# A change to a kernel

A Trainium2 kernel in Tile for eight cores. Each change is traced through the code before it is run; then its result is given, and at the end why.

## The inputs

From the reference program:

~~~python
D_MODEL = 1024
BATCH = 1
SEQ = 256
DEPTH = 2
N_MIXERS = 2
A_HEADS = 8
A_HEAD_DIM = D_MODEL // A_HEADS
MOBA_BLOCK = 256
MOBA_TOPK = 3
MOBA_QCHUNK = 64
R_HEADS = 4
R_QK_DIM = D_MODEL // R_HEADS
R_V_DIM = 2 * D_MODEL // R_HEADS
R_CHUNK = 128
D_FF = 4 * D_MODEL
ROPE_THETA = 10000.0
EPS = 1e-6
NEG = -1e30
N_A = (DEPTH + 1) // 2
N_R = DEPTH // 2
kernel_name = "moba_retention_hybrid_trunk"
_drawn_inputs = setup_float32
def setup_float32(seed: int = 0) -> dict:
    key = jax.random.key(0)
    ks = jax.random.split(key, 12)
    f32 = jnp.float32
    D = D_MODEL
    return {
        "x": jax.random.normal(ks[0], (BATCH, SEQ, D), f32),
        "norm_mix_g": 1.0 + 0.05 * jax.random.normal(ks[1], (DEPTH, D), f32),
        "norm_mlp_g": 1.0 + 0.05 * jax.random.normal(ks[2], (DEPTH, D), f32),
        "a_w_qkv": jax.random.normal(ks[3], (N_A, D, 3 * D), f32) * D ** -0.5,
        "a_q_gain": 1.0 + 0.05 * jax.random.normal(ks[4], (N_A, A_HEAD_DIM), f32),
        "a_k_gain": 1.0 + 0.05 * jax.random.normal(ks[5], (N_A, A_HEAD_DIM), f32),
        "a_w_o": jax.random.normal(ks[6], (N_A, D, D), f32) * D ** -0.5,
        "r_w_in": jax.random.normal(ks[7], (N_R, D, 6 * D), f32) * D ** -0.5,
        "r_w_out": jax.random.normal(ks[8], (N_R, 2 * D, D), f32) * (2 * D) ** -0.5,
        "mlp_w1": jax.random.normal(ks[9], (DEPTH, D, D_FF), f32) * D ** -0.5,
        "mlp_w2": jax.random.normal(ks[10], (DEPTH, D_FF, D), f32) * D_FF ** -0.5,
    }
def setup_float32(seed=0):
    import zlib
    import numpy as np
    out = dict(_drawn_inputs(seed))
    spreads = {}
    factors = {'a_q_gain': 4.726, 'a_k_gain': 4.112}
    for name, (base, spread) in spreads.items():
        noise = np.random.default_rng([zlib.crc32(name.encode()), seed]).standard_normal(out[name].shape)
        drawn = base * np.exp(spread * noise) if base else spread * noise
        out[name] = __import__('jax').numpy.asarray(drawn.astype(out[name].dtype))
    for name, factor in factors.items():
        out[name] = (out[name] * factor).astype(out[name].dtype)
    return out
def setup_inputs():
    return {k: jnp.asarray(v).astype(jnp.bfloat16) for k, v in setup_float32(0).items()}
~~~

## The kernel

This version passes the check below.

~~~python
import numpy as np
import ml_dtypes
import concourse.bass as bass
from concourse.libnrt import PhysicalAddress
from concourse.replica_groups import get_dma_mask_from_physical, get_hbm_peer, logical_to_physical_core_id
from concourse import mybir
F32 = mybir.dt.float32
BF = mybir.dt.bfloat16
ALU = mybir.AluOpType
ACT = mybir.ActivationFunctionType
AX = mybir.AxisListType
P = 128
C8 = ("core_a", "core_b", "hbm")
EPS = 1e-6
THETA = 10000.0
def input_shard_spec():
    return {
        "norm_mlp_g": (None, C8),
        "a_w_o": (None, None, C8),
        "r_w_out": (None, C8, None),
        "mlp_w1": (None, None, C8),
        "mlp_w2": (None, C8, None),
    }
def _tables():
    pos = np.arange(256, dtype=np.float64)
    inv = THETA ** (-np.arange(64, dtype=np.float64) / 64)
    ang = (pos[:, None] * inv[None, :]).reshape(2, P, 64).transpose(1, 0, 2)
    rope_a = np.stack([np.cos(ang), np.sin(ang)], 2)
    inv = THETA ** (-np.arange(128, dtype=np.float64) / 128)
    ang = inv[:, None] * pos[None, :]
    rope_r = np.stack([np.cos(ang), np.sin(ang)], 1)
    s = np.arange(P)[:, None]
    t = np.arange(256)[None, :]
    dec = []
    for core in range(8):
        lg = np.log1p(-(2.0 ** (-5.0 - core // 2)))
        d = np.where(t >= s, np.exp(lg * np.maximum(t - s, 0)), 0.0) / 16.0
        dec.append(d)
    dec = np.concatenate(dec, 0)
    f = lambda a: np.ascontiguousarray(a, dtype=np.float32)
    return f(rope_a), f(rope_r), f(dec)
def kernel(tc, ins, outs):
    nc = tc.nc
    out = outs[0]
    V, S, G, T, SP = nc.vector, nc.scalar, nc.gpsimd, nc.tensor, nc.sync
    rope_a_np, rope_r_np, dec_np = _tables()
    d_rope_a = nc.inline_tensor(rope_a_np, name="rope_a")
    d_rope_r = nc.inline_tensor(rope_r_np, name="rope_r")
    d_dec = nc.inline_tensor(dec_np, name="decay")
    ET = mybir.EngineType
    TT = (0, 1)
    with (
        tc.sbuf_pool(name="sb", bufs=1) as sb,
        tc.psum_pool(name="ps", bufs=1) as ps,
        tc.manual_schedule(engines={ET.PE, ET.DVE, ET.Activation, ET.Pool, ET.SP}),
    ):
        def tile(shape, dt, name):
            return sb.tile(shape, dt, name=name)
        _n = [0]
        def psum(shape, dt=F32):
            _n[0] += 1
            return ps.tile(shape, dt, name=f"ps{_n[0]}", tag="b", bufs=7)
        xt = [tile([P, 1024], BF, f"xt{t}") for t in TT]
        gin = tile([8, P], BF, "gin")
        grow = tile([P, 256], BF, "grow")
        gow = tile([4, P], BF, "gow")
        wqkv = tile([P, 3, 8, P], BF, "wqkv")
        rope_a = [tile([P, 2, 64], F32, f"rope_a{t}") for t in TT]
        x0 = tile([P, 2, P], BF, "x0")
        wo = tile([P, 8, P], BF, "wo")
        w1 = [tile([P, 8, 512], BF, f"w1_{i}") for i in range(2)]
        w2 = [tile([P, 4, 1024], BF, f"w2_{i}") for i in range(2)]
        win = tile([P, 8, 768], BF, "win")
        wout = tile([P, 2, 1024], BF, "wout")
        rope_r = tile([P, 2, 256], F32, "rope_r")
        dec = tile([P, 256], F32, "dec")
        V.memset(grow[:], 0.0)
        load = SP.dma_start
        S.dma_start(out=xt[0][:], in_=ins["x"][0, 0:P, :])
        S.dma_start(out=gin[:], in_=ins["norm_mix_g"][0].rearrange("(k c) -> k c", c=P))
        S.dma_start(out=grow[0:1, P:256], in_=ins["a_k_gain"][0:1, :])
        S.preload_act_table_set("natural_log_exp_and_others")
        G.dma_start(out=rope_a[0][:], in_=d_rope_a[:, 0, :, :])
        G.dma_start(out=grow[0:1, 0:P], in_=ins["a_q_gain"][0:1, :])
        pid = SP.partition_id()
        ident_t = tile([P, P], BF, "ident")
        G.memset(ident_t[:], 0.0)
        G.affine_select(ident_t[:], ident_t[:], [[-1, P]], ALU.not_equal, 1.0, base=0, channel_multiplier=1)
        def load_w(j):
            load(
                out=wqkv[:, j],
                in_=ins["a_w_qkv"][0, :, bass.ds(pid * P + j * 1024, P)].rearrange("(k p) c -> p k c", p=P),
            )
        load_w(1)
        load_w(0)
        load(out=rope_a[1][:], in_=d_rope_a[:, 1, :, :])
        load(out=xt[1][:], in_=ins["x"][0, P : 2 * P, :])
        load_w(2)
        wz = tile([P, 512], BF, "wz")
        V.memset(wz[:], 0.0)
        pwarm = ps.tile([P, 512], F32, name="pwarm", tag="d", bufs=1)
        def warm(n, cols=512):
            for _ in range(n):
                T.matmul(pwarm[:, 0:cols], lhsT=wz[:, 0:P], rhs=wz[:, 0:cols], start=True, stop=True)
        mhalf1 = tile([P, 1], F32, "mhalf1")
        V.memset(mhalf1[:], -0.5)
        eps_c = tile([P, 1], F32, "eps_c")
        V.memset(eps_c[:], EPS)
        lnd_c = tile([P, 1], F32, "lnd_c")
        V.memset(lnd_c[:], float(-0.5 * np.log(128.0)))
        ones_c = tile([P, 1], BF, "ones_c")
        V.memset(ones_c[:], 1.0)
        one_r = tile([P, 2, P], BF, "one_r")
        V.memset(one_r[:, 0, :], 1.0)
        V.memset(one_r[:, 1, :], -1.0)
        V.memset(gow[:], 0.0)
        ones_b = tile([P, P], BF, "ones_b")
        G.memset(ones_b[:], 1.0)
        one8 = tile([P, 8], F32, "one8")
        V.memset(one8[:], 1.0)
        mask_t = tile([P, P], BF, "maskb")
        id32 = tile([P, P], F32, "id32")
        G.memset(mask_t[:], 0.0)
        G.affine_select(mask_t[:], mask_t[:], [[-1, P]], ALU.is_ge, -1e30, base=0, channel_multiplier=1)
        G.tensor_copy(id32[:], ident_t[:])
        ident, maskb = ident_t[:], mask_t[:]
        SYNC = mybir.DependencyInfo(mybir.DependencyClass.Sync, mybir.DependencyReason.DATA)
        def after(point, items):
            for dst, src in items:
                i = load(out=dst, in_=src)
                if point is not None:
                    tc.add_manual_dep(i.ins, point.ins.name, SYNC, reason="release")
        def chunks(dst, src, step):
            return [(dst[:, a : a + step], src[:, a : a + step]) for a in range(0, dst.shape[1], step)]
        L_w1 = [chunks(w1[i], ins["mlp_w1"][i].rearrange("(k p) f -> p k f", p=P), 1) for i in range(2)]
        def halves(dst, src):
            return [
                (dst[:, k, h * 512 : (h + 1) * 512], src[:, k, h * 512 : (h + 1) * 512])
                for k in range(dst.shape[1])
                for h in range(2)
            ]
        L_w2 = [halves(w2[i], ins["mlp_w2"][i].rearrange("(k p) f -> p k f", p=P)) for i in range(2)]
        wi = ins["r_w_in"][0]
        L_win = []
        mine_off = (pid % 2) * 1024 + (pid // 2) * 256
        for j, off in enumerate([mine_off, pid * 256 + 2048, pid * 256 + 4096]):
            L_win.append(
                [
                    (
                        win[:, k : k + 2, j * 256 : (j + 1) * 256],
                        wi[k * P : (k + 2) * P, bass.ds(off, 256)].rearrange("(k p) c -> p k c", p=P),
                    )
                    for k in (0, 2, 4, 6)
                ]
            )
        L_rope = [(rope_r[:], d_rope_r[:, :, :])]
        L_dec = [(dec[:], d_dec[bass.ds(pid * P, P), :])]
        L_wout = halves(wout, ins["r_w_out"][0].rearrange("(k p) f -> p k f", p=P))
        L_wo = chunks(wo, ins["a_w_o"][0].rearrange("(k p) c -> p k c", p=P), 4)
        L_gow = [
            (gow[0:2, :], ins["norm_mlp_g"][:, :]),
            (gow[2:3, :], ins["norm_mix_g"][1:2, bass.ds(pid * P, P)]),
            (x0[:], ins["x"][0, :, bass.ds(pid * P, P)].rearrange("(t p) c -> p t c", p=P)),
        ]
        after(None, L_gow + L_wo + L_w1[0][0:6])
        og = [tile([P, 2, 8, 64], BF, f"og{t}") for t in TT]
        xg = [[tile([P, 8, P] if i == 1 else [P, 2, 8, 64], BF, f"xg{i}{t}") for t in TT] for i in range(3)]
        U2 = [slice(0, 64), slice(64, 128)]
        rg = [[tile([P, 8, P], BF, f"rg{i}{t}") for t in TT] for i in range(3)]
        sg = [[tile([P, 8], F32, f"sg{i}{t}") for t in TT] for i in range(3)]
        yg = [tile([P, 8], F32, f"yg{t}") for t in TT]
        fg = [tile([P, 8, P], BF, "fg0")]
        rh = [tile([P, 8, 64], BF, f"rh{h}") for h in range(2)]
        fh = [tile([P, 8, 64], BF, f"fh{h}") for h in range(2)]
        xo = tile([P, 2, 64], F32, "xo")
        rg[2].pop()
        qk = [tile([P, 2, 2, P], BF, f"qk{t}") for t in TT]
        recv = og + sum(xg, []) + sum(rg, []) + sum(sg, []) + yg + fg[0:1] + rh + qk + fh + [xo]
        with tc.collective(
            replica_groups=[list(range(8))], shared_outs=[b[:] for b in recv], sems=len(recv) + 3 + 8
        ) as cc:
            sem = {id(b): cc.sems[i] for i, b in enumerate(recv)}
            def gather(dst, src):
                pat = "R p f -> S p R f" if len(dst.shape) == 3 else "R p f -> S p (R f)"
                n = cc.remote_dma_broadcast_einops(dst[:], src, remote_sem=sem[id(dst)], repeat=pat)
                cc.wait_inc(sem[id(dst)], n, acquire=[dst[:]])
            sem_u = {id(b): cc.sems[len(recv) + 3 + i] for i, b in enumerate(og + sum(xg, []))}
            def gather_u(dst, u, src):
                m = (sem if u == 0 else sem_u)[id(dst)]
                d = dst[:, u] if len(dst.shape) == 4 else dst[:, :, U2[u]]
                n = cc.remote_dma_broadcast_einops(d, src, remote_sem=m, repeat="R p f -> S p R f")
                cc.wait_inc(m, n, acquire=[d])
            def a2a(dst, src):
                n = cc.remote_dma_broadcast_einops(
                    dst[:], src, remote_sem=sem[id(dst)], rearrange="R p S f -> S p R f"
                )
                cc.wait_inc(sem[id(dst)], n, acquire=[dst[:]])
            def pair_exchange(t, src):
                m, done = sem[id(qk[t])], cc.sems[len(recv) + t]
                for arm in tc.SwitchCoreId([ET.Pool], n=128):
                    peer = get_hbm_peer(arm.pa)
                    dst = qk[t][:, arm.logical % 2]
                    cc.remote_dma_fused(
                        [
                            bass.RemoteDMATransfer(
                                dma_engine_mask=peer.peer_dma_mask,
                                src=src,
                                dsts=[
                                    bass.Dst(dst, rid=arm.pa.rid, pnc=arm.pa.pnc, write_sem=m.sem),
                                    bass.Dst(dst, rid=peer.peer_routing_id, pnc=peer.peer_pid, write_sem=m.sem),
                                ],
                            )
                        ],
                        local_sem=done,
                    )
                cc.wait_inc(m, 2 * 16, acquire=[qk[t][:]])
                cc.wait_inc(done, 16, acquire_for_writing=[src])
            def spread(src):
                m, done = sem[id(xo)], cc.sems[len(recv) + 2]
                for arm in tc.SwitchCoreId([ET.Pool], n=512):
                    rank = arm.logical % 8
                    chip = [
                        PhysicalAddress.from_phys(
                            logical_to_physical_core_id(arm.logical - rank + r, arm.node_id_4), node_id=arm.node_id_4
                        )
                        for r in range(8)
                    ]
                    masks = [[get_dma_mask_from_physical(a.phys, b.phys) for b in chip] for a in chip]
                    for c in range(2):
                        r = 2 * (rank % 4) + c
                        cc.remote_dma(
                            xo[:, rank // 4], src[:, 64 * c : 64 * c + 64], remote_sem=m,
                            pid=chip[r].pnc, routing_id=chip[r].rid, dma_engine_mask=masks[rank][r], local_sem=done,
                        )
                    sent = sum(bin(masks[rank][2 * (rank % 4) + c]).count("1") for c in range(2))
                    got = sum(bin(masks[o][rank]).count("1") for o in (rank // 2, 4 + rank // 2))
                    cc.wait_inc(m, got, acquire=[xo[:]])
                    cc.wait_inc(done, sent, acquire_for_writing=[src])
            gb = tile([P, 2, 2, P], F32, "gb")
            ctab = tile([P, 2, 2, P], F32, "ctab")
            stab = tile([P, 2, 2, P], F32, "stab")
            def gain_rows():
                pg = psum([P, 2, 2, P])
                g2 = grow[:].rearrange("p (j c) -> p j c", j=2)
                T.matmul(pg[:, :, 0, :], lhsT=one_r[:, 0, :], rhs=g2, start=True, stop=True)
                T.matmul(pg[:, :, 1, 0:64], lhsT=one_r[:, 1, :], rhs=g2[:, :, 64:128], start=True, stop=True)
                T.matmul(pg[:, :, 1, 64:128], lhsT=one_r[:, 0, :], rhs=g2[:, :, 0:64], start=True, stop=True)
                for j in (1, 0):
                    S.copy(gb[:, j], pg[:, j])
            def rope_table(E, t, j, v):
                tab = (ctab, stab)[v][:, j, t].rearrange("p (h c) -> p h c", h=2)
                E.tensor_tensor(
                    tab,
                    rope_a[t][:, v].unsqueeze(1).broadcast_to([P, 2, 64]),
                    gb[:, j, v].rearrange("p (h c) -> p h c", h=2),
                    ALU.mult,
                )
            g0T = tile([P, 8], F32, "g0T")
            hT = [tile([P, 8, P], BF, f"hT{t}") for t in TT]
            msx = [tile([P, 1], F32, f"msx{t}") for t in TT]
            rsx = [tile([P, 1], F32, f"rsx{t}") for t in TT]
            epx = [tile([P, 1], F32, f"epx{t}") for t in TT]
            def gain0():
                pg = psum([P, 8], BF)
                T.transpose(pg[:], gin[:], ident[0:8, 0:8])
                V.tensor_copy(g0T[:], pg[:])
            def xT_mm(t, nv):
                pa = psum([P, nv, P], BF)
                pb = psum([P, 8 - nv, P], BF)
                for k in range(8):
                    T.transpose(pa[:, k, :] if k < nv else pb[:, k - nv, :], xt[t][:, k * P : (k + 1) * P], ident)
                return pa, pb
            def xT_copy(t, nv, pa, pb):
                V.tensor_tensor(
                    hT[t][:, 0:nv, :], pa[:], g0T[:, 0:nv].unsqueeze(2).broadcast_to([P, nv, P]), ALU.mult
                )
                for k in range(nv, 8):
                    S.activation(hT[t][:, k, :], pb[:, k - nv, :], ACT.Copy, scale=g0T[:, k : k + 1])
            junk = [tile([P, 1024], BF, f"junk{t}") for t in TT]
            mhalf = tile([P, 2], F32, "mhalf")
            def xstat0():
                S.activation(junk[0][:], xt[0][:], ACT.Square, scale=1.0 / 32.0, accum_out=msx[0][:])
            def xstat1(h):
                c = slice(h * 512, (h + 1) * 512)
                if h == 0:
                    S.activation(
                        junk[1][:, c], xt[1][:, c], ACT.Square, scale=1.0 / 32.0, accum_out=mhalf[:, 0:1]
                    )
                else:
                    V.scalar_tensor_tensor(
                        junk[1][:, c], xt[1][:, c], 1.0 / 1024.0, xt[1][:, c], ALU.mult, ALU.mult,
                        accum_out=mhalf[:, 1:2],
                    )
            def xsum1():
                G.tensor_tensor(msx[1][:], mhalf[:, 0:1], mhalf[:, 1:2], ALU.add)
            def xeps(t):
                G.tensor_scalar(epx[t][:], msx[t][:], EPS, EPS, ALU.add, ALU.mult)
            def xrstd(t):
                if t == 1:
                    G.tensor_scalar(rsx[t][:], msx[t][:], EPS, None, ALU.add)
                    G.tensor_tensor(rsx[t][:], rsx[t][:], mhalf1[:], ALU.pow)
                    return
                S.activation(rsx[t][:], msx[t][:], ACT.Ln, bias=eps_c[:])
                S.activation(rsx[t][:], rsx[t][:], ACT.Exp, scale=-0.5)
            qT = [tile([P, P], BF, f"qT{t}") for t in TT]
            kT = [tile([P, P], BF, f"kT{t}") for t in TT]
            vv = [tile([P, P], BF, f"vv{t}") for t in TT]
            def qkv_mm(t, j):
                u = psum([P, P])
                for k in range(8):
                    T.matmul(u[:], lhsT=hT[t][:, k, :], rhs=wqkv[:, j, k], start=k == 0, stop=k == 7)
                return u
            def sumsq(u, t, j):
                nm = f"{t}{j}"
                ms = tile([P, 1], F32, "msq" + nm)
                jk = tile([P, P], BF, "jkq" + nm)
                S.activation(jk[:], u[:], ACT.Square, scale=P ** -0.5, accum_out=ms[:])
                return ms
            def fac_ln(ms, t):
                S.activation(ms[:], ms[:], ACT.Ln, bias=epx[t][:])
            def fac_exp(ms, t, j):
                f = tile([P, 1], F32, f"fqk{t}{j}")
                S.activation(f[:], ms[:], ACT.Exp, scale=-0.5, bias=lnd_c[:] if j == 0 else 0.0)
                return f
            ra = [[tile([P, P], F32, f"ra{t}{j}") for j in range(2)] for t in TT]
            rb = [[tile([P, P], F32, f"rb{t}{j}") for j in range(2)] for t in TT]
            rr = [[tile([P, P], BF, f"rr{t}{j}") for j in range(2)] for t in TT]
            def rope_mul(u, t, j, part):
                a, b, M = ra[t][j], rb[t][j], ALU.mult
                if part == 0:
                    V.tensor_tensor(a[:], u[:], ctab[:, j, t], M)
                else:
                    V.tensor_tensor(b[:, 0:64], u[:, 64:128], stab[:, j, t, 0:64], M)
                    V.tensor_tensor(b[:, 64:128], u[:, 0:64], stab[:, j, t, 64:128], M)
            def rope_add(t, j):
                dst = rr[t][0] if j == 0 else ra[t][1]
                V.tensor_tensor(dst[:], ra[t][j][:], rb[t][j][:], ALU.add)
            def rope(u, t, j):
                rope_mul(u, t, j, 0)
                rope_mul(u, t, j, 1)
                rope_add(t, j)
            def k_scale(t, f):
                S.activation(rr[t][1][:], ra[t][1][:], ACT.Copy, scale=f[:])
            def to_T(src):
                pt = psum([P, P], BF)
                T.transpose(pt[:], src[:], ident)
                return pt
            def v_scale(t, u):
                S.activation(vv[t][:], u[:], ACT.Copy, scale=rsx[t][:])
            def scores(t):
                n = (t + 1) * P
                pS = psum([P, n])
                for s in range(t + 1):
                    T.matmul(pS[:, s * P : (s + 1) * P], lhsT=qT[t][:], rhs=kT[s][:], start=True, stop=s < t)
                T.matmul(pS[:, t * P : n], lhsT=ident, rhs=maskb, start=False, stop=True)
                return pS
            def row_max(t, pS, fq):
                nm = tile([P, 1], F32, f"nm{t}")
                V.reduce_max(nm[:], pS[:], axis=AX.X, negate=True)
                V.tensor_tensor(nm[:], nm[:], fq[:], ALU.mult)
                return nm
            def exps(t, pS, nm, fq):
                pr = tile([P, (t + 1) * P], BF, f"pr{t}")
                sm = tile([P, 1], F32, f"sm{t}")
                S.activation(pr[:], pS[:], ACT.Exp, bias=nm[:], scale=fq[:], accum_out=sm[:])
                return pr, sm
            def norm_p(t, pr, sm):
                V.reciprocal(sm[:], sm[:])
                V.tensor_scalar(pr[:], pr[:], sm[:], None, ALU.mult)
            def probs_T(t, pr):
                pt = psum([P, t + 1, P], BF)
                for s in range(t + 1):
                    T.transpose(pt[:, s, :], pr[:, s * P : (s + 1) * P], ident)
                return pt
            def probs_copy(t, pt):
                pT = tile([P, t + 1, P], BF, f"pT{t}")
                V.tensor_copy(pT[:], pt[:])
                return pT
            def attn_out(t, pT):
                po = [psum([P, 64]) for _ in U2]
                for u, c in enumerate(U2):
                    for s in range(t + 1):
                        T.matmul(po[u][:], lhsT=vv[s][:], rhs=pT[:, s, c], start=s == 0, stop=s == t)
                for u in range(2):
                    ob = tile([P, 64], BF, f"ob{t}{u}")
                    i = V.tensor_copy(ob[:], po[u][:])
                    gather_u(og[t], u, ob[:])
                return i
            gT = tile([P, 4], F32, "gT")
            xres = [[tile([P, P], F32, f"xr{i}{t}") for t in TT] for i in range(4)]
            xgo = [[tile([P, P], F32, f"xgo{i}{t}") for t in TT] for i in range(3)]
            def gcol(i):
                j = (0, 2, 1)[i]
                return gT[:, j : j + 1]
            def residual_mm():
                pg = psum([P, 4], BF)
                T.transpose(pg[:], gow[:], ident[0:4, 0:4])
                S.copy(gT[:], pg[:])
                px = psum([P, 2, P], BF)
                for t in TT:
                    T.transpose(px[:, t, :], x0[:, t, :], ident)
                return px
            def residual_copy(t, px):
                S.copy(xres[0][t][:], px[:, t, :])
            def residual_gain(t, px):
                if t == 0:
                    S.activation(xgo[0][0][:], px[:, 0, :], ACT.Copy, scale=gcol(0))
                else:
                    G.tensor_scalar(xgo[0][t][:], xres[0][t][:], gcol(0), None, ALU.mult)
            rs1 = [tile([P, 1], F32, f"rs1{t}") for t in TT]
            epy = [tile([P, 1], F32, f"epy{t}") for t in TT]
            rs2 = [[tile([P, 1], F32, f"rq{i}{t}") for t in TT] for i in range(3)]
            ss_ = {}
            def advance_send(i, t, u, pacc):
                xs = tile([P, 64], BF, f"xs{i}{t}{u}")
                p = V.scalar_tensor_tensor(xs[:], pacc, gcol(i), xgo[i][t][:, U2[u]], ALU.mult, ALU.add)
                gather_u(xg[i][t], u, xs[:])
                return p
            def advance(i, t, pacc, between=None, defer=False, sent=False):
                p = None
                for u in range(2):
                    if not sent:
                        p = advance_send(i, t, u, pacc[u])
                if between:
                    between()
                def rest():
                    for u, c in enumerate(U2):
                        V.tensor_tensor(xres[i + 1][t][:, c], pacc[u], xres[i][t][:, c], ALU.add)
                    sq = tile([P, P], BF, f"sq{i}{t}")
                    S.activation(sq[:], xres[i + 1][t][:], ACT.Square, scale=1.0 / 32.0)
                    ss_[i, t] = sq
                if defer:
                    return p, rest
                rest()
                return p
            def send_stat(i, t):
                pss = psum([P, 1])
                T.matmul(pss[:], lhsT=ss_[i, t][:], rhs=ones_c[:], start=True, stop=True)
                ss = tile([P, 1], F32, f"ss{i}{t}")
                p = V.tensor_copy(ss[:], pss[:])
                gather(sg[i][t], ss[:])
                if i < 2:
                    V.tensor_scalar(xgo[i + 1][t][:], xres[i + 1][t][:], gcol(i + 1), None, ALU.mult)
                return p
            def stat(i, t):
                jk = tile([P, 8], F32, f"jst{i}{t}")
                ms = tile([P, 1], F32, f"mst{i}{t}")
                V.scalar_tensor_tensor(jk[:], sg[i][t][:], EPS / 8.0, one8[:], ALU.add, ALU.mult, accum_out=ms[:])
                V.reciprocal(rs2[i][t][:], ms[:])
                if i == 1:
                    V.tensor_scalar(rs1[t][:], ms[:], 4.0, None, ALU.mult)
                    G.tensor_tensor(rs1[t][:], rs1[t][:], mhalf1[:], ALU.pow)
                    V.tensor_scalar(epy[t][:], ms[:], EPS, None, ALU.mult)
            def wo_u(t, u):
                pa = psum([P, 64])
                for h in range(8):
                    T.matmul(pa[:], lhsT=wo[:, h, :], rhs=og[t][:, u, h, :], start=h == 0, stop=h == 7)
                return pa[:]
            def wo_mm(t):
                return [wo_u(t, u) for u in range(2)]
            def partial_mm(i, t, wk, lhs, scale, between=None, at=4, dve=(1, 3)):
                nk = len(lhs)
                pb = tile([P, 8, P], BF, f"pb{i}{t}")
                py = [psum([P, 2, P]) for _ in range(4)]
                for k0 in range(0, nk, 2):
                    for n in range(4):
                        if between and 2 * k0 + n == at:
                            between()
                        for k in range(k0, min(k0 + 2, nk)):
                            T.matmul(
                                py[n][:], lhsT=lhs[k], rhs=wk[:, k, n * 256 : (n + 1) * 256],
                                start=k == 0, stop=k == nk - 1,
                            )
                for n in range(4):
                    dst = pb[:, n * 2 : (n + 1) * 2, :]
                    if n not in dve:
                        S.activation(dst, py[n][:], ACT.Copy, scale=scale)
                    elif isinstance(scale, float):
                        p = V.tensor_copy(dst, py[n][:])
                    else:
                        p = V.tensor_scalar(dst, py[n][:], scale, None, ALU.mult)
                a2a(rg[i][t], pb[:])
                return p
            def partial_halves(wk, lhs, scale):
                py = [[psum([P, 4, 64]) for _ in range(2)] for _ in range(2)]
                for k0 in (0, 2):
                    for h in range(2):
                        for g in range(2):
                            for k in (k0, k0 + 1):
                                w = wk[:, k, 512 * h : 512 * h + 512].rearrange("p (s c) -> p s c", s=8)
                                T.matmul(
                                    py[h][g][:], lhsT=lhs[k],
                                    rhs=w[:, 4 * g : 4 * g + 4, :],
                                    start=k == 0, stop=k == 3,
                                )
                for h in range(2):
                    pb = tile([P, 8, 64], BF, f"pbh{h}")
                    S.activation(pb[:, 0:4, :], py[h][0][:], ACT.Copy, scale=scale)
                    p = V.tensor_scalar(pb[:, 4:8, :], py[h][1][:], scale, None, ALU.mult)
                    a2a(rh[h], pb[:])
                return p
            def reduce_T(i, t):
                pr_ = [psum([P, 64]) for _ in U2]
                order = (0, 1, 4, 5, 6, 7, 2, 3)
                for u, c in enumerate(U2):
                    for r in order:
                        w = dF[t][:, r // 2, c] if i == 1 else ident[:, c]
                        T.matmul(pr_[u][:], lhsT=rg[i][t][:, r, :], rhs=w, start=r == 0, stop=r == 3)
                return [a[:] for a in pr_]
            def up_mm(l, i, t, h, between=None):
                pu = psum([P, 2, P])
                for m in range(2):
                    if m == 1 and between:
                        between()
                    c = (2 * h + m) * P
                    for u, cu in enumerate(U2):
                        for k in range(8):
                            T.matmul(
                                pu[:, m, cu], lhsT=w1[l][:, k, c : c + P], rhs=xg[i][t][:, u, k, :],
                                start=k == 0, stop=k == 7,
                            )
                return pu
            def mlp_up_u(l, i, t, between=None, mid=None):
                pu = [psum([P, 2, P]) for _ in range(2)]
                for u, cu in enumerate(U2):
                    if u == 1 and between:
                        between()
                    for m in range(4):
                        if u == 0 and m == 2 and mid:
                            mid()
                        for k in range(8):
                            T.matmul(
                                pu[m // 2][:, m % 2, cu], lhsT=w1[l][:, k, m * P : (m + 1) * P],
                                rhs=xg[i][t][:, u, k, :], start=k == 0, stop=k == 7,
                            )
                return up_act(l, t, 0, pu[0]) + up_act(l, t, 1, pu[1])
            def up_act(l, t, h, pu):
                r = tile([P, 2, P], BF, f"r{l}{t}{h}")
                a = tile([P, 2, P], BF, f"a{l}{t}{h}")
                S.activation(r[:], pu[:], ACT.Relu)
                V.tensor_tensor(a[:], r[:], r[:], ALU.mult)
                return [a[:, 0, :], a[:, 1, :]]
            def mlp_up_h(l, i, t, h, between=None):
                return up_act(l, t, h, up_mm(l, i, t, h, between))
            def mlp_up(l, i, t):
                return mlp_up_h(l, i, t, 0) + mlp_up_h(l, i, t, 1)
            vr = [tile([P, 256], BF, f"vr{t}") for t in TT]
            def ret_mine(t, between=None, before_rope=None, mid_rope=None):
                tok = slice(t * P, (t + 1) * P)
                A = tile([P, 2, P], F32, f"rrA{t}")
                B = tile([P, 2, P], F32, f"rrB{t}")
                mk = tile([P, 2, P], BF, f"mk{t}")
                pq = [psum([P, P]) for _ in range(2)]
                cos, sin = rope_r[:, 0, tok], rope_r[:, 1, tok]
                for h in range(2):
                    if h == 1 and between:
                        between()
                    for u, cu in enumerate(U2):
                        for k in range(8):
                            T.matmul(
                                pq[h][:, cu], lhsT=win[:, k, h * P : (h + 1) * P], rhs=xg[1][t][:, k, cu],
                                start=k == 0, stop=k == 7,
                            )
                    if h == 0 and before_rope:
                        before_rope()
                    V.tensor_tensor(A[:, h, :], pq[h][:], cos, ALU.mult)
                    if h == 0:
                        V.tensor_tensor(B[:, 1, :], pq[0][:], sin, ALU.mult)
                        if mid_rope:
                            mid_rope()
                    else:
                        V.scalar_tensor_tensor(B[:, 0, :], pq[1][:], -1.0, sin, ALU.mult, ALU.mult)
                V.tensor_tensor(mk[:], A[:], B[:], ALU.add)
                pair_exchange(t, mk[:])
            def ret_v(t, between=None, at=4):
                pv = psum([P, 256])
                for k in range(8):
                    if k == at and between:
                        between()
                    T.matmul(pv[:], lhsT=xg[1][t][:, k, :], rhs=win[:, k, 256:512], start=k == 0, stop=k == 7)
                S.copy(vr[t][:], pv[:])
            RS = [tile([P, P], F32, f"RS{t}") for t in TT]
            dF = [tile([P, 4, P], BF, f"dF{t}") for t in TT]
            def ret_rs(t):
                dg = tile([P, P], BF, f"dg{t}")
                S.activation(dg[:], ident, ACT.Copy, scale=rs1[t][:])
                return dg
            def ret_rs_bc(t, dg):
                pr_ = psum([P, P])
                T.matmul(pr_[:], lhsT=ones_b[:], rhs=dg[:], start=True, stop=True)
                S.copy(RS[t][:], pr_[:])
            def ret_g_mm(t):
                pg = psum([P, 2, P])
                for m in range(2):
                    for k in range(8):
                        T.matmul(
                            pg[:, m, :], lhsT=win[:, k, 512 + m * P : 512 + (m + 1) * P], rhs=xg[1][t][:, k, :],
                            start=k == 0, stop=k == 7,
                        )
                return pg
            def ret_tanh(t, pg):
                th = tile([P, 2, P], F32, f"th{t}")
                gs = tile([P, 2, P], F32, f"gs{t}")
                V.tensor_tensor(gs[:], pg[:], RS[t][:].unsqueeze(1).broadcast_to([P, 2, P]), ALU.mult)
                S.activation(th[:], gs[:], ACT.Tanh)
                return gs, th
            def ret_silu(t, gs, th):
                V.scalar_tensor_tensor(gs[:], th[:], 1.0, gs[:], ALU.add, ALU.mult)
                return gs
            PTs = {}
            def ret_S(t):
                for s in range(t + 1):
                    pS = psum([P, P])
                    for h in range(2):
                        T.matmul(pS[:], lhsT=qk[s][:, 1, h, :], rhs=qk[t][:, 0, h, :], start=h == 0, stop=h == 1)
                    b = tile([P, P], BF, f"PT{t}{s}")
                    d = dec[:, (t - s) * P : (t - s + 1) * P]
                    V.scalar_tensor_tensor(b[:], pS[:], rs2[1][s][:], d, ALU.mult, ALU.mult)
                    PTs[t, s] = b
            def ret_Y(t):
                py = psum([P, 2, P])
                for e in range(2):
                    for s in range(t + 1):
                        T.matmul(
                            py[:, e, :], lhsT=vr[s][:, e * P : (e + 1) * P], rhs=PTs[t, s][:],
                            start=s == 0, stop=s == t,
                        )
                return py
            def ret_ysq(t, py):
                sq = tile([P, 2, P], BF, f"ysq{t}")
                return sq, S.activation(sq[:], py[:], ACT.Square, scale=512 ** -0.5)
            def ret_ystat(t, sq):
                ss = tile([P, 1], F32, f"yss{t}")
                pss = psum([P, 1])
                for e in range(2):
                    T.matmul(pss[:], lhsT=sq[:, e, :], rhs=ones_c[:], start=e == 0, stop=e == 1)
                V.tensor_copy(ss[:], pss[:])
                gather(yg[t], ss[:])
            def ret_z(t, py, gs):
                z = tile([P, 2, P], BF, f"z{t}")
                V.tensor_tensor(z[:], py[:], gs[:], ALU.mult)
                return [z[:, 0, :], z[:, 1, :]]
            def ret_F(t):
                ms = tile([P, 4], F32, f"msy{t}")
                F_ = tile([P, 4], F32, f"F{t}")
                y2 = yg[t][:].rearrange("p (h c) -> p h c", c=2)
                V.scalar_tensor_tensor(ms[:], y2[:, :, 0], epy[t][:], y2[:, :, 1], ALU.add, ALU.add)
                G.tensor_tensor(F_[:], ms[:], mhalf1[:].broadcast_to([P, 4]), ALU.pow)
                return F_
            def ret_dF(t, F_):
                for h in range(4):
                    if h < 2:
                        S.activation(dF[t][:, h, :], ident, ACT.Copy, scale=F_[:, h : h + 1])
                    else:
                        V.tensor_scalar(dF[t][:, h, :], ident, F_[:, h : h + 1], None, ALU.mult)
            xtok = [tile([P, P], F32, f"xtok{t}") for t in TT]
            def final_prep(t):
                px = psum([P, P])
                T.transpose(px[:], xres[3][t][:], id32[:])
                S.copy(xtok[t][:], px[:])
            def final(t):
                pr_ = psum([P, P])
                for r in range(8):
                    T.matmul(pr_[:], lhsT=ident, rhs=rg[2][t][:, r, :], start=r == 0, stop=r == 7)
                fb = tile([P, P], BF, f"fb{t}")
                V.tensor_tensor(fb[:], pr_[:], xtok[t][:], ALU.add)
                gather(fg[t], fb[:])
            def final_half(h):
                pr_ = psum([P, 64])
                for r in range(8):
                    T.matmul(pr_[:], lhsT=ident, rhs=rh[h][:, r, :], start=r == 0, stop=r == 7)
                fb = tile([P, 64], BF, f"fbh{h}")
                V.tensor_tensor(fb[:], pr_[:], xo[:, h, :], ALU.add)
                gather(fh[h], fb[:])
            def store(t, point):
                i = SP.dma_start(
                    out=out[0, t * P : (t + 1) * P, :].rearrange("p (r f) -> p r f", r=8), in_=fg[t][:]
                )
                if point is not None:
                    tc.add_manual_dep(i.ins, point.ins.name, SYNC, reason="release")
            def store_half(h):
                SP.dma_start(
                    out=out[0, P : 2 * P, 512 * h : 512 * h + 512].rearrange("p (r f) -> p r f", r=8), in_=fh[h][:]
                )
            warm(5)
            gain0()
            xstat0()
            xT_copy(0, 6, *xT_mm(0, 6))
            xeps(0)
            gain_rows()
            rope_table(G, 0, 1, 0)
            rope_table(V, 0, 1, 1)
            rope_table(G, 0, 0, 0)
            rope_table(G, 0, 0, 1)
            warm(1)
            k0 = qkv_mm(0, 1)
            ms = sumsq(k0, 0, 1)
            rope(k0, 0, 1)
            fac_ln(ms, 0)
            f = fac_exp(ms, 0, 1)
            xrstd(0)
            k_scale(0, f)
            for j in (1, 0):
                for v in range(2):
                    rope_table(G, 1, j, v)
            warm(2)
            q0 = qkv_mm(0, 0)
            rope(q0, 0, 0)
            ms = sumsq(q0, 0, 0)
            px1 = xT_mm(1, 7)
            ktp = to_T(rr[0][1])
            S.copy(kT[0][:], ktp[:])
            fac_ln(ms, 0)
            qtp = to_T(rr[0][0])
            S.copy(qT[0][:], qtp[:])
            fq0 = fac_exp(ms, 0, 0)
            xT_copy(1, 7, *px1)
            xstat1(0)
            warm(1)
            pS0 = scores(0)
            nm0 = row_max(0, pS0, fq0)
            k1 = qkv_mm(1, 1)
            xstat1(1)
            p0 = exps(0, pS0, nm0, fq0)
            v0 = qkv_mm(0, 2)
            ms1 = sumsq(k1, 1, 1)
            xsum1()
            xeps(1)
            v_scale(0, v0)
            q1 = qkv_mm(1, 0)
            norm_p(0, *p0)
            mq1 = sumsq(q1, 1, 0)
            fac_ln(ms1, 1)
            f = fac_exp(ms1, 1, 1)
            rope_mul(k1, 1, 1, 0)
            rope_mul(k1, 1, 1, 1)
            pt0 = probs_T(0, p0[0])
            pT0 = probs_copy(0, pt0)
            v1 = qkv_mm(1, 2)
            rope_add(1, 1)
            k_scale(1, f)
            rope_mul(q1, 1, 0, 0)
            after(attn_out(0, pT0), L_w1[0][6:8] + L_w2[0][0:1])
            rope_mul(q1, 1, 0, 1)
            rope_add(1, 0)
            xrstd(1)
            px = residual_mm()
            residual_gain(0, px)
            warm(2)
            ktp = to_T(rr[1][1])
            S.copy(kT[1][:], ktp[:])
            warm(1)
            qtp = to_T(rr[1][0])
            S.copy(qT[1][:], qtp[:])
            fac_ln(mq1, 1)
            fq1 = fac_exp(mq1, 1, 0)
            residual_copy(0, px)
            residual_copy(1, px)
            pa = [wo_u(0, 0)]
            pS1 = scores(1)
            pa.append(wo_u(0, 1))
            after(advance_send(0, 0, 0, pa[0]), L_w2[0][1:3])
            nm1 = row_max(1, pS1, fq1)
            after(advance_send(0, 0, 1, pa[1]), L_w2[0][3:6])
            residual_gain(1, px)
            v_scale(1, v1)
            p1 = exps(1, pS1, nm1, fq1)
            S.preload_act_table_set("exp_and_others")
            advance(0, 0, pa, lambda: norm_p(1, *p1), sent=True)
            warm(4)
            pT1 = []
            def probs1():
                pT1.append(probs_copy(1, probs_T(1, p1[0])))
            def attn1():
                after(attn_out(1, pT1[0]), L_w2[0][6:8] + L_win[0][0:2])
            a0 = mlp_up_u(0, 0, 0, attn1, probs1)
            send_stat(0, 0)
            def wo1():
                after(advance(0, 1, wo_mm(1)), L_win[0][2:4] + L_win[2][0:1])
                stat(0, 0)
            p = partial_mm(0, 0, w2[0], a0, rs2[0][0][:], wo1, 1)
            send_stat(0, 1)
            after(p, L_rope + L_win[2][1:4])
            a1 = mlp_up_u(0, 0, 1)
            after(advance(1, 0, reduce_T(0, 0)), L_win[1])
            stat(0, 1)
            after(
                partial_mm(
                    0, 1, w2[0], a1, rs2[0][1][:], lambda: after(send_stat(1, 0), L_dec)
                ),
                [],
            )
            stat(1, 0)
            ret_mine(0)
            dg = ret_rs(0)
            g0 = ret_g_mm(0)
            ret_rs_bc(0, dg)
            g0 = ret_tanh(0, g0)
            after(advance(1, 1, reduce_T(0, 1)), L_wout + L_w1[1][0:3])
            gs0 = ret_silu(0, *g0)
            ret_v(0, lambda: ret_S(0), 6)
            send_stat(1, 1)
            sq0, i = ret_ysq(0, ret_Y(0))
            after(i, L_w1[1][3:7])
            z0 = ret_z(0, ret_Y(0), gs0)
            fb_ = []
            ret_mine(1, None, lambda: (ret_ystat(0, sq0), stat(1, 1)), lambda: fb_.append(ret_F(0)))
            dg = ret_rs(1)
            after(partial_mm(1, 0, wout, z0, 1.0, dve=(1,)), L_w1[1][7:8] + L_w2[1][0:4])
            ret_dF(0, fb_[0])
            g1 = ret_g_mm(1)
            ret_rs_bc(1, dg)
            g1 = ret_tanh(1, g1)
            ret_v(1, lambda: ret_S(1), 3)
            gs1 = ret_silu(1, *g1)
            p, rest = advance(2, 0, reduce_T(1, 0), defer=True)
            after(p, L_w2[1][4:5])
            z1 = ret_z(1, ret_Y(1), gs1)
            sq1, i = ret_ysq(1, ret_Y(1))
            after(i, L_w2[1][5:8])
            warm(1)
            rest()
            partial_mm(1, 1, wout, z1, 1.0, lambda: ret_ystat(1, sq1), 1)
            F1 = ret_F(1)
            i = mlp_up_h(1, 2, 0, 0)
            pu = up_mm(1, 2, 0, 1, lambda: send_stat(2, 0))
            ret_dF(1, F1)
            i = i + up_act(1, 0, 1, pu)
            stat(2, 0)
            partial_mm(2, 0, w2[1], i, rs2[2][0][:], lambda: advance(2, 1, reduce_T(1, 1)), 0)
            final_prep(0)
            final_prep(1)
            send_stat(2, 1)
            i = mlp_up(1, 2, 1)
            spread(xtok[1][:])
            stat(2, 1)
            p = partial_halves(w2[1], i, rs2[2][1][:])
            final(0)
            store(0, p)
            final_half(0)
            final_half(1)
            for h in range(2):
                store_half(h)
~~~

## The check

Each version is built for the chip and then run in the instruction-level simulator with its race detector on. The run must end, and the outputs must be finite and agree with the reference within bounds. A version can fail by a data race, a semaphore race, a deadlock, NaN or inf, wrong values, a read of memory that it has not written, or a refusal by the build. The simulator fills memory that was never written with NaN and refuses most reads of bytes that still belong to an earlier tile. Tile gives a tile its slot at its first write; tiles of one tag take their slots in the order in which the code first writes them, while other ready work may be reordered; a deadlock over slots is found when the kernel is built. The race detector takes semaphore waits and drains, with what follows from them, as order. Queue order serves between TensorE's matmuls and transposes, except in the row-tile case below; on another engine it does not order a compute instruction's write after an earlier compute instruction's read, whatever the distance. It also counts as data races, when nothing orders them, two engines on one PSUM bank and 32-partition quadrant, reads included; two matmuls from different row tiles of one tiling mode into one bank and quadrant; and two Pool instructions in which different Q7 cores both read or both write the same 16 partitions, the cores being counted from each operand's start partition. A wait on an engine's compute instruction covers its earlier compute instructions. Most reads of SBUF or PSUM bytes last written under another tensor's name are refused, padding included.

## Change 1, to the kernel above

~~~diff
--- before.py
+++ after.py
@@ -29,24 +29,17 @@
     inv = THETA ** (-np.arange(128, dtype=np.float64) / 128)
     ang = inv[:, None] * pos[None, :]
     rope_r = np.stack([np.cos(ang), np.sin(ang)], 1)
-    s = np.arange(P)[:, None]
-    t = np.arange(256)[None, :]
-    dec = []
-    for core in range(8):
-        lg = np.log1p(-(2.0 ** (-5.0 - core // 2)))
-        d = np.where(t >= s, np.exp(lg * np.maximum(t - s, 0)), 0.0) / 16.0
-        dec.append(d)
-    dec = np.concatenate(dec, 0)
+    lg = np.repeat(np.log1p(-(2.0 ** (-5.0 - np.arange(8) // 2))), P)[:, None]
     f = lambda a: np.ascontiguousarray(a, dtype=np.float32)
-    return f(rope_a), f(rope_r), f(dec)
+    return f(rope_a), f(rope_r), f(lg)
 def kernel(tc, ins, outs):
     nc = tc.nc
     out = outs[0]
     V, S, G, T, SP = nc.vector, nc.scalar, nc.gpsimd, nc.tensor, nc.sync
-    rope_a_np, rope_r_np, dec_np = _tables()
+    rope_a_np, rope_r_np, lg_np = _tables()
     d_rope_a = nc.inline_tensor(rope_a_np, name="rope_a")
     d_rope_r = nc.inline_tensor(rope_r_np, name="rope_r")
-    d_dec = nc.inline_tensor(dec_np, name="decay")
+    d_lg = nc.inline_tensor(lg_np, name="log_decay")
     ET = mybir.EngineType
     TT = (0, 1)
     with (
@@ -74,6 +67,8 @@
         wout = tile([P, 2, 1024], BF, "wout")
         rope_r = tile([P, 2, 256], F32, "rope_r")
         dec = tile([P, 256], F32, "dec")
+        age = tile([P, 256], F32, "age")
+        lg = tile([P, 1], F32, "lg")
         V.memset(grow[:], 0.0)
         load = SP.dma_start
         S.dma_start(out=xt[0][:], in_=ins["x"][0, 0:P, :])
@@ -108,6 +103,8 @@
         V.memset(eps_c[:], EPS)
         lnd_c = tile([P, 1], F32, "lnd_c")
         V.memset(lnd_c[:], float(-0.5 * np.log(128.0)))
+        ln16_c = tile([P, 1], F32, "ln16_c")
+        V.memset(ln16_c[:], float(-np.log(16.0)))
         ones_c = tile([P, 1], BF, "ones_c")
         V.memset(ones_c[:], 1.0)
         one_r = tile([P, 2, P], BF, "one_r")
@@ -154,11 +151,11 @@
                 ]
             )
         L_rope = [(rope_r[:], d_rope_r[:, :, :])]
-        L_dec = [(dec[:], d_dec[bass.ds(pid * P, P), :])]
         L_wout = halves(wout, ins["r_w_out"][0].rearrange("(k p) f -> p k f", p=P))
         L_wo = chunks(wo, ins["a_w_o"][0].rearrange("(k p) c -> p k c", p=P), 4)
         L_gow = [
             (gow[0:2, :], ins["norm_mlp_g"][:, :]),
+            (lg[:], d_lg[bass.ds(pid * P, P), :]),
             (gow[2:3, :], ins["norm_mix_g"][1:2, bass.ds(pid * P, P)]),
             (x0[:], ins["x"][0, :, bass.ds(pid * P, P)].rearrange("(t p) c -> p t c", p=P)),
         ]
@@ -544,6 +541,11 @@
                 return up_act(l, t, h, up_mm(l, i, t, h, between))
             def mlp_up(l, i, t):
                 return mlp_up_h(l, i, t, 0) + mlp_up_h(l, i, t, 1)
+            def ages():
+                G.iota(age[:], [[1, 256]], base=0, channel_multiplier=-1, allow_small_or_imprecise_dtypes=True)
+                G.affine_select(age[:], age[:], [[1, 256]], ALU.is_ge, 1e6, base=0, channel_multiplier=-1)
+            def decay():
+                S.activation(dec[:], age[:], ACT.Exp, scale=lg[:], bias=ln16_c[:])
             vr = [tile([P, 256], BF, f"vr{t}") for t in TT]
             def ret_mine(t, between=None, before_rope=None, mid_rope=None):
                 tok = slice(t * P, (t + 1) * P)
@@ -589,15 +591,23 @@
                 pr_ = psum([P, P])
                 T.matmul(pr_[:], lhsT=ones_b[:], rhs=dg[:], start=True, stop=True)
                 S.copy(RS[t][:], pr_[:])
-            def ret_g_mm(t):
+            def ret_g_mm(t, between=None, at=12):
                 pg = psum([P, 2, P])
                 for m in range(2):
                     for k in range(8):
+                        if between and 8 * m + k == at:
+                            between()
                         T.matmul(
                             pg[:, m, :], lhsT=win[:, k, 512 + m * P : 512 + (m + 1) * P], rhs=xg[1][t][:, k, :],
                             start=k == 0, stop=k == 7,
                         )
                 return pg
+            def ret_g_part(t, pg, m):
+                for k in range(8):
+                    T.matmul(
+                        pg[:, m, :], lhsT=win[:, k, 512 + m * P : 512 + (m + 1) * P], rhs=xg[1][t][:, k, :],
+                        start=k == 0, stop=k == 7,
+                    )
             def ret_tanh(t, pg):
                 th = tile([P, 2, P], F32, f"th{t}")
                 gs = tile([P, 2, P], F32, f"gs{t}")
@@ -703,6 +713,7 @@
             for j in (1, 0):
                 for v in range(2):
                     rope_table(G, 1, j, v)
+            ages()
             warm(2)
             q0 = qkv_mm(0, 0)
             rope(q0, 0, 0)
@@ -776,47 +787,51 @@
             a0 = mlp_up_u(0, 0, 0, attn1, probs1)
             send_stat(0, 0)
             def wo1():
-                after(advance(0, 1, wo_mm(1)), L_win[0][2:4] + L_win[2][0:1])
+                after(advance(0, 1, wo_mm(1)), L_win[0][2:4] + L_win[1][0:1])
                 stat(0, 0)
             p = partial_mm(0, 0, w2[0], a0, rs2[0][0][:], wo1, 1)
             send_stat(0, 1)
-            after(p, L_rope + L_win[2][1:4])
+            after(p, L_rope + L_win[1][1:4])
+            decay()
             a1 = mlp_up_u(0, 0, 1)
-            after(advance(1, 0, reduce_T(0, 0)), L_win[1])
+            after(advance(1, 0, reduce_T(0, 0)), L_win[2])
             stat(0, 1)
             after(
-                partial_mm(
-                    0, 1, w2[0], a1, rs2[0][1][:], lambda: after(send_stat(1, 0), L_dec)
-                ),
-                [],
+                partial_mm(0, 1, w2[0], a1, rs2[0][1][:], lambda: send_stat(1, 0)),
+                L_wout[0:2],
             )
             stat(1, 0)
             ret_mine(0)
             dg = ret_rs(0)
-            g0 = ret_g_mm(0)
+            ret_v(0)
             ret_rs_bc(0, dg)
+            p, rest = advance(1, 1, reduce_T(0, 1), defer=True)
+            after(p, L_wout[2:4] + L_w1[1][0:3])
+            g0 = ret_g_mm(0, lambda: ret_S(0), 11)
+            rest()
             g0 = ret_tanh(0, g0)
-            after(advance(1, 1, reduce_T(0, 1)), L_wout + L_w1[1][0:3])
+            py0 = ret_Y(0)
+            sq0, i = ret_ysq(0, py0)
+            after(i, L_w1[1][3:8])
             gs0 = ret_silu(0, *g0)
-            ret_v(0, lambda: ret_S(0), 6)
-            send_stat(1, 1)
-            sq0, i = ret_ysq(0, ret_Y(0))
-            after(i, L_w1[1][3:7])
-            z0 = ret_z(0, ret_Y(0), gs0)
-            fb_ = []
-            ret_mine(1, None, lambda: (ret_ystat(0, sq0), stat(1, 1)), lambda: fb_.append(ret_F(0)))
+            z0 = ret_z(0, py0, gs0)
+            ret_mine(1, lambda: stat(1, 1), lambda: (send_stat(1, 1), ret_ystat(0, sq0)))
+            F0 = ret_F(0)
             dg = ret_rs(1)
-            after(partial_mm(1, 0, wout, z0, 1.0, dve=(1,)), L_w1[1][7:8] + L_w2[1][0:4])
-            ret_dF(0, fb_[0])
-            g1 = ret_g_mm(1)
+            g1 = psum([P, 2, P])
+            ret_g_part(1, g1, 0)
+            after(partial_mm(1, 0, wout, z0, 1.0, dve=(1,)), L_w2[1][0:4])
+            ret_dF(0, F0)
+            ret_g_part(1, g1, 1)
             ret_rs_bc(1, dg)
             g1 = ret_tanh(1, g1)
             ret_v(1, lambda: ret_S(1), 3)
             gs1 = ret_silu(1, *g1)
             p, rest = advance(2, 0, reduce_T(1, 0), defer=True)
             after(p, L_w2[1][4:5])
-            z1 = ret_z(1, ret_Y(1), gs1)
-            sq1, i = ret_ysq(1, ret_Y(1))
+            py1 = ret_Y(1)
+            z1 = ret_z(1, py1, gs1)
+            sq1, i = ret_ysq(1, py1)
             after(i, L_w2[1][5:8])
             warm(1)
             rest()
~~~

### Trace

1. Diff, in order.
 - `_tables`: the [1024,256] decay table becomes `lg`, [1024,1].
 - `kernel`: `d_lg` replaces `d_dec`; new SBUF tiles `age` [P,256] F32, `lg` [P,1], `ln16_c` [P,1] (memset to -ln 16).
 - `L_dec` goes; an `lg` load joins `L_gow`.
 - New `ages()` (two Pool instructions) and `decay()` (one ScalarE Exp into `dec`).
 - `ret_g_mm` gains a hook; `ret_g_part` writes one half of `pg`.
 - Schedule: `L_win[1]` and `L_win[2]` swap places; `L_wout` and `L_w1[1]` are split differently; `ret_v(0)` moves before `ret_g_mm(0)`; `advance(1,1)` is deferred; `ret_Y` runs once per token tile, with two readers; `send_stat(1,1)`, `stat(1,1)`, `ret_F(0)` move; `g1` is held across `partial_mm(1,0)`.

2. Table values. `np.repeat(..., P)[:, None]` gives rows 128c to 128c+127 the value log1p(-2^(-5-c//2)); precedence makes `np.arange(8) // 2` bind first, as in the old loop. `d_lg[bass.ds(pid * P, P), :]` is [128,1], matching `lg`. The load is on SP, where `pid` was read. It has no release point, so it is issued early.

3. Does `age` hold t - s? `iota` with `[[1,256]]`, base 0, multiplier -1 gives t - s: partition 0 runs 0..255, partition 64 runs -64..191, partition 127 runs -127..128. All are exact in F32. `affine_select` with the same expression and `is_ge` keeps t >= s and fills 1e6 elsewhere; the polarity agrees with `maskb`, which keeps p - j >= 0 and fills -1e30 above the diagonal.

4. Then exp(lg*age - ln16) = exp(lg*(t-s))/16, the old entry. In the masked area, core 0 has about -0.0317*1e6 = -31750 and cores 6 and 7 about -3914; both exponents lie far below the fp32 range, so exp saturates to 0 rather than NaN. The Trainium skill gives exp a measured maximum near 165 ULP over [1,2), tiny beside the bf16 cast of `PT`.

5. Pool order: `affine_select` reads and writes what `iota` wrote. Both operands start at partition 0, so each core touches only its own 16 partitions, and Tile puts the dependency on `age`. Neither operand is in PSUM.

6. `decay()` uses `scale=lg[:], bias=ln16_c[:]`, two [P,1] F32 pointers, the form already in `exps`. Its table: `S.preload_act_table_set("exp_and_others")` precedes it, and that set contains exp. Writers before it in code are the `lg` DMA, `ln16_c` memset and `ages()`; its first reader is `ret_S(0)` with `dec[:, 0:128]`, then `ret_S(1)` with both halves. Those are DVE reads after a ScalarE write of the same tile, which Tile tracks.

7. Are all weights still loaded before use? `L_win[0]`: [0:2] at `attn1`, [2:4] at `wo1`. `L_win[1]`: [0:1] then [1:4]. `L_win[2]` whole after `advance(1, 0, ...)`. `ret_v` reads columns 256:512 (j=1), `ret_g_mm` 512:768 (j=2). `L_wout` has 2*2 = 4 items: [0:2], [2:4]. `L_w1[1]` has 8: [0:3], [3:8]. `L_w2[1]` has 8: [0:4], [4:5], [5:8]. Nothing is dropped or doubled, and each load appears before its reader.

8. Could SP's in-order loads block a release point? The points from `advance(1,0)` to `partial_mm(1,0)` run: `advance(1,0)`, `partial_mm(0,1)`, `advance(1,1)`, `ysq0`, `partial_mm(1,0)`. `ysq0` needs `win`, `dec`, `qk`, none behind its own point. `partial_mm(1,0)` needs `wout`, released two points earlier. `w1[1]` is first read by `mlp_up_h(1, 2, 0, 0)`, later than all of these. No cycle appears.

9. PSUM slots, tag `b`, 7 banks. Around `ret_g_mm(0)`: two `reduce_T(0,1)` tiles wait for `rest()`, plus `pg`, plus `pS` from the hook: 4. `rest()` comes straight after and needs no later bank. In `ret_mine(1)`: `pq[0]`, then two `pss`, then `pq[1]`: 4. Across `partial_mm(1,0)`: `g1` plus four `py` = 5; afterwards `g1` plus the `RS` tile. Later, `ret_v(1)` holds `pv` with two `pS`; then two reduce tiles, `py1`, and after `rest()` four `py` plus one `pss`: at most 5 to 7, with the older ones freed by instructions already earlier in code.

10. Does a split group lose sums? At `at=11` the break is m=1, k=3; `ret_S(0)` writes another bank, and its `start` clears only that one. For `g1`, half 0 ends at k=7 before half 1 starts; the second `start` clears the bank's written-bits but, as the Trainium skill states, not data. Half 0 survives and nothing adds to it again.

11. Sharpest suspicion: `py0` and `py1` are now read by both ScalarE (`ret_ysq`) and DVE (`ret_z`), where formerly each had its own `ret_Y`. The Trainium skill counts ACT against DVE reads of one bank and quadrant as a collision. Are they ordered? Both read the same tensor, and Tile serialises any same-bank pair of two engines within a tensor. `q0` relies on exactly that: `rope(q0, 0, 0)` on DVE and `sumsq(q0, 0, 0)` on ScalarE. For `py1` the order is DVE then ScalarE, also tracked.

12. Deferred state. `send_stat(1,1)` needs `ss_[1,1]`, made in `rest()`, called before `ret_tanh(0)`. `advance_send(1,1)` reads `xgo[1][1]`, written by `send_stat(0,1)`. `stat(1,1)` runs as `between` at h==1, after `before_rope` issued the `sg[1][1]` gather at h==0; hence every core sends before it blocks. `ret_ystat(0)` gathers `yg[0]` before `ret_F(0)` reads it, and `epy[0]` came from `stat(1, 0)`. `ret_rs(1)` follows `stat(1,1)`. `ret_dF(0, F0)` precedes `reduce_T(1, 0)`.

13. Semaphores: no receive buffer or `cc.sems` index changes, and each wait keeps its count. The removed `fb_` list has no remaining reader. SBUF growth is little over 1 KiB per partition.

14. Weighing: values, loads, banks and collective order all hold. The riskiest new access is the double reading of `py0` and `py1`, closed by Tile's same-bank ordering on one tile; next is `g1` held across four banks, closed by 5 of 7. The version is expected to pass.

Verdict before the run: it passes the check (chance of passing: 88 in 100).

### Result

The version passed the check.

## Why change 1 passed

A near version read memory that it had not written, or went out of bounds:

~~~text
concourse.bass_interp.WorkerFailure: Worker process crashed during simulation: 3 (exit code 1), 4 (exit code 1), 5 (exit code 1), 6 (exit code 1), 7 (exit code 1)
Worker 3 raised RuntimeError: Attempt to read data for sbuf tensor sg11_198 (id: 54) accessed memory that's uninitialized
(The other workers' errors are in this exception's `raised`, and on stderr.)
~~~

From that version to this one:

~~~diff
--- before.py
+++ after.py
@@ -816,5 +816,5 @@
             gs0 = ret_silu(0, *g0)
             z0 = ret_z(0, py0, gs0)
-            ret_mine(1, lambda: send_stat(1, 1), lambda: ret_ystat(0, sq0), lambda: stat(1, 1))
+            ret_mine(1, lambda: stat(1, 1), lambda: (send_stat(1, 1), ret_ystat(0, sq0)))
             F0 = ret_F(0)
             dg = ret_rs(1)
~~~

The near version differs in the order of the `sg[1][1]` exchange and its reader inside `ret_mine(1, ...)`. `send_stat(1, 1)` calls `gather(sg[i][t], ss[:])` with `i` and `t` both 1, which sends and then declares the count through `cc.wait_inc(..., acquire=[dst[:]])`. Of this core's accesses to that buffer, only the later ones wait for the count. That rule comes from the tools' source as settled; in code order, `stat(1, 1)` must therefore follow the gather.

`ret_mine` calls `before_rope` and `mid_rope` at `h == 0` and `between` at `h == 1`. The passing line, `ret_mine(1, lambda: stat(1, 1), lambda: (send_stat(1, 1), ret_ystat(0, sq0)))`, puts the gather at `h == 0` and the read at `h == 1`.

The near version gave `send_stat(1, 1)` as `between` and `stat(1, 1)` as `mid_rope`. The first hook on the line thus ran last: `stat` read `sg[1][1]` before any send or wait had been declared for it. The message names this buffer, `sg11_198`, as uninitialized.

The other risks close too. `ss_[1, 1]` exists because `rest()` precedes, and the two readers of `py0` are ordered within one tensor by Tile's bank-level dependencies.

On a chip. No chip run of this version is shown, and a pass in the simulator leaves that open.

The trace in hindsight. The forecast was right. Step 12 decided it: it placed `before_rope` with the `sg[1][1]` gather at `h == 0` and `stat(1,1)` as `between` at `h == 1`, the very order that the near version reverses. Step 14 ranked the double reading of `py0` and `py1` as the riskiest access, while the recorded failure lay at step 12's place. The pass settles, in the simulator, the doubts over the shared `py0` and `py1`, the polarity of `affine_select` and the generated decay values, and, at the build, the one over the `g1` bank held across `partial_mm(1, 0, ...)`. No step rested on left-out lines.

To carry over. When a send and the read of its received buffer are moved between hooks of one helper, follow the order in which the helper calls the hooks, not the order of the arguments: the gather that declares the wait must come before the read in the code.
